# A change to a kernel

A Trainium2 kernel in Tile. Each change is traced through the code before it is run; then its result is given, and at the end why.

## The inputs

From the reference program:

~~~python
D_MODEL = 1024
BATCH = 1
SEQ = 1024
DEPTH = 4
N_MIXERS = 4
EPS = 1e-6
CONV_WIDTH = 1024
CONV_K = 3
FOX_HEADS = 8
FOX_HEAD_DIM = 128
FOX_WIDTH = FOX_HEADS * FOX_HEAD_DIM
Q_BLOCK = 128
GDN_HEADS = 8
GDN_HEAD_DIM = 128
GDN_WIDTH = GDN_HEADS * GDN_HEAD_DIM
GDN_CONV_K = 4
GDN_CHUNK = 64
SWA_HEADS = 16
SWA_KV_HEADS = 4
SWA_GROUP = SWA_HEADS // SWA_KV_HEADS
SWA_HEAD_DIM = 64
SWA_WIDTH = SWA_HEADS * SWA_HEAD_DIM
SWA_KV_WIDTH = SWA_KV_HEADS * SWA_HEAD_DIM
WINDOW = 128
ROPE_THETA = 10000.0
N_CONV_LAYERS = (DEPTH + 3) // 4
N_FOX_LAYERS = (DEPTH + 2) // 4
N_GDN_LAYERS = (DEPTH + 1) // 4
N_SWA_LAYERS = DEPTH // 4
kernel_name = "hybrid_interleaved_mixers"
_drawn_inputs = setup_inputs
def setup_inputs(seed: int = 0) -> dict:
    key = jax.random.key(seed)
    ks = jax.random.split(key, 24)
    f32 = jnp.float32
    D = D_MODEL
    def lin(k, shape):
        return jax.random.normal(k, shape, f32) * (shape[-2] ** -0.5)
    x = jax.random.normal(ks[0], (BATCH, SEQ, D), f32)
    offset = jax.random.randint(ks[1], (BATCH, 1), 0, 1024, dtype=jnp.int32)
    positions = offset + jnp.arange(SEQ, dtype=jnp.int32)[None, :]
    norm_w = 1.0 + 0.1 * jax.random.normal(ks[2], (DEPTH, D), f32)
    final_norm_w = 1.0 + 0.1 * jax.random.normal(ks[3], (D,), f32)
    conv_w_in = lin(ks[4], (N_CONV_LAYERS, D, 4 * CONV_WIDTH))
    conv_w_conv = jax.random.normal(ks[5], (N_CONV_LAYERS, CONV_K, CONV_WIDTH), f32) * (CONV_K ** -0.5)
    conv_w_out = lin(ks[6], (N_CONV_LAYERS, CONV_WIDTH, D))
    fox_w_in = lin(ks[7], (N_FOX_LAYERS, D, 4 * FOX_WIDTH + FOX_HEADS))
    fox_b_f = jax.random.uniform(ks[8], (N_FOX_LAYERS, FOX_HEADS), f32, 1.0, 5.0)
    fox_w_out = lin(ks[9], (N_FOX_LAYERS, FOX_WIDTH, D))
    gdn_w_in = lin(ks[10], (N_GDN_LAYERS, D, 4 * GDN_WIDTH + 2 * GDN_HEADS))
    gdn_w_conv = jax.random.normal(ks[11], (N_GDN_LAYERS, GDN_CONV_K, 3 * GDN_WIDTH), f32) * (GDN_CONV_K ** -0.5)
    gdn_a_log = jnp.log(jax.random.uniform(ks[12], (N_GDN_LAYERS, GDN_HEADS), f32, 1.0, 16.0))
    dt = jnp.exp(jax.random.uniform(ks[13], (N_GDN_LAYERS, GDN_HEADS), f32, math.log(1e-3), math.log(1e-1)))
    gdn_dt_bias = dt + jnp.log(-jnp.expm1(-dt))
    gdn_norm_w = 1.0 + 0.1 * jax.random.normal(ks[14], (N_GDN_LAYERS, GDN_HEAD_DIM), f32)
    gdn_w_out = lin(ks[15], (N_GDN_LAYERS, GDN_WIDTH, D))
    swa_w_in = lin(ks[16], (N_SWA_LAYERS, D, 2 * SWA_WIDTH + 2 * SWA_KV_WIDTH))
    swa_sinks = 0.5 * jax.random.normal(ks[17], (N_SWA_LAYERS, SWA_HEADS), f32)
    swa_w_out = lin(ks[18], (N_SWA_LAYERS, SWA_WIDTH, D))
    return {"x": x, "positions": positions, "norm_w": norm_w, "final_norm_w": final_norm_w,
            "conv_w_in": conv_w_in, "conv_w_conv": conv_w_conv, "conv_w_out": conv_w_out,
            "fox_w_in": fox_w_in, "fox_b_f": fox_b_f, "fox_w_out": fox_w_out,
            "gdn_w_in": gdn_w_in, "gdn_w_conv": gdn_w_conv, "gdn_a_log": gdn_a_log, "gdn_dt_bias": gdn_dt_bias,
            "gdn_norm_w": gdn_norm_w, "gdn_w_out": gdn_w_out,
            "swa_w_in": swa_w_in, "swa_sinks": swa_sinks, "swa_w_out": swa_w_out}
def setup_inputs(seed=0):
    import zlib
    import numpy as np
    out = dict(_drawn_inputs(seed))
    spreads = {}
    factors = {'swa_sinks': 22.402}
    for name, (base, spread) in spreads.items():
        noise = np.random.default_rng([zlib.crc32(name.encode()), seed]).standard_normal(out[name].shape)
        drawn = base * np.exp(spread * noise) if base else spread * noise
        out[name] = __import__('jax').numpy.asarray(drawn.astype(out[name].dtype))
    for name, factor in factors.items():
        out[name] = (out[name] * factor).astype(out[name].dtype)
    return out
~~~

## The kernel

This version passes the check below. Parts that the changes do not touch are left out, as marked.

~~~python
import itertools
import math
from contextlib import ExitStack
import numpy as np
import concourse.bass as bass
import concourse.tile as tile
from concourse import bass_utils, mybir
from concourse.masks import make_identity
from concourse._compat import with_exitstack
F32 = mybir.dt.float32
F32R = mybir.dt.float32r
I32 = mybir.dt.int32
# ... lines 13 to 17 left out
P = 128
D = 1024
S = 1024
NC_ = D // P
NH = 2
HT = S // NH
EPS = 1e-6
WB = 6
NB = 3
def finish(steps):
    while True:
        try:
            next(steps)
        except StopIteration as e:
            return e.value
class Core:
    def __init__(self, ctx, tc, a):
# ... lines 35 to 37 left out
        self.const = ec(tc.tile_pool(name="const", bufs=1))
        self.act = ec(tc.tile_pool(name="act", bufs=1))
        self.wp = ec(tc.tile_pool(name="wp", bufs=1))
        self.wk = ec(tc.tile_pool(name="wk", bufs=1))
        self.small = ec(tc.tile_pool(name="small", bufs=2))
        self.ps = ec(tc.tile_pool(name="ps", bufs=1, space=PSUM))
# ... lines 44 to 48 left out
        self.ident = self.const.tile([P, P], F32, name="ident")
# ... lines 50 to 54 left out
        nc.gpsimd.affine_select(out=self.cmask, in_=self.cmask, pattern=[[-1, P]], compare_op=ALU.is_ge,
                                fill=1e30, base=0, channel_multiplier=1)
        self.mhalf = self.const.tile([P, 8], F32, name="mhalf")
# ... lines 58 to 60 left out
    def params(self):
        nc, a = self.nc, self.a
        rows = [("norm_w", 4 * NC_), ("conv_w_conv", 3 * NC_), ("gdn_norm_w", 1), ("final_norm_w", NC_)]
        nr = sum(r for _, r in rows)
        prow = self.tmp("hf", 2)[:nr, :P]
        self.pcol, at = {}, 0
        for nm, r in rows:
            src = a[nm].flatten().rearrange("(r p) -> r p", p=P)
# ... lines 69 to 78 stand in the diff
    def psum(self, tag, bufs=None):
        n = {"pj": 3, "tr": 2}.get(tag, 1) if bufs is None else bufs
        return self.ps.tile([P, 512], F32, name="ps_" + tag, tag=tag, bufs=n)
    def load_w(self, src, cols=P, eng=None):
        return [self.load_wk(src[j * 512:(j + 1) * 512, :], cols, eng) for j in range(2)]
    def load_wk(self, src, cols, eng=None):
        nc = self.nc
        raw = self.wp.tile([P, 4, P], F32, name="wraw", bufs=3)
        nc.sync.dma_start(out=raw[:, :, :cols], in_=src.rearrange("(c p) n -> p c n", p=P))
        return self.split_w(raw, cols, eng)
    def split_w(self, raw, cols, eng=None):
        nc = self.nc
        hi = self.wp.tile([P, 4, P], F32R, name="whi", bufs=WB)
        lo = self.wp.tile([P, 4, P], F32R, name="wlo", bufs=WB)
# ... lines 93 to 95 left out
    def proj(self, w, half, m=P):
        return finish(self.proj_steps(w, half, m))
    def proj_steps(self, w, half, m=P, ps=None, cs=range(NC_)):
        nc = self.nc
        ps = self.psum("pj") if ps is None else ps
        for c in cs:
            hi, lo = w[c // 4]
            hi, lo = hi[:, c % 4, :m], lo[:, c % 4, :m]
            xhi, xlo = self.hhi[c][half], self.hlo[c][half]
            nc.tensor.matmul(ps[:m, :], hi, xhi, start=(c == 0), stop=False)
            nc.tensor.matmul(ps[:m, :], hi, xlo, start=False, stop=False)
            nc.tensor.matmul(ps[:m, :], lo, xhi, start=False, stop=(c == NC_ - 1))
            yield 64
        return ps
    def tmp(self, name, bufs=1):
        return self.wk.tile([P, HT], F32, name=name, tag=name, bufs=bufs)
    def gate2(self, w, c, half):
        finish(self.gate2_steps(w, c, half))
    def gate2_steps(self, w, c, half):
        nc = self.nc
        ps = yield from self.proj_steps(w, half)
        y = self.Y[c][half]
        nc.scalar.activation(y, ps, AF.Tanh, scale=0.5)
        nc.vector.scalar_tensor_tensor(y, y, 1.0, ps, op0=ALU.add, op1=ALU.mult)
    def split_y(self, c, half):
        nc = self.nc
        y = self.Y[c][half]
        nc.scalar.copy(self.hhi[c][half], y)
        nc.vector.tensor_tensor(self.hlo[c][half], y, self.hhi[c][half].bitcast(F32), op=ALU.subtract)
# ... lines 125 to 146 left out
    def start(self, layer, wsrc, st):
        nc = self.nc
        x = self.a["x"]
        self.pre = None
        self.xb = []
        for half in range(NH):
            ssq = self.small.tile([P, 4], F32, name="ssq")
            for b in range(4):
# ... lines 155 to 159 left out
                if b % 2:
                    nc.vector.tensor_tensor_reduce(jk, xt, xt, 1.0, 0.0, ALU.mult, ALU.add, ssq[:, b:b + 1])
                else:
                    nc.scalar.activation(jk, xt, AF.Square, accum_out=ssq[:, b:b + 1])
                self.xb.append(xt)
            if self.pre is None:
                self.params()
                self.pre = self.load_w(wsrc, eng=nc.vector)
            rs = self.rstd_from(ssq, 4)
            for b in range(4):
                for q in range(2):
                    t = self.Y[2 * b + q][half]
                    src = self.xb[half * 4 + b][:, q * 512:(q + 1) * 512]
                    if b % 2:
                        nc.scalar.mul(t, src, rs[:, b:b + 1])
                    else:
                        nc.vector.tensor_scalar(t, src, rs[:, b:b + 1], None, op0=ALU.mult)
            for c in range(NC_):
# ... lines 178 to 182 left out
                hi = self.hhi[c][half]
# ... lines 184 to 187 left out
        for half in range(NH):
# ... lines 189 to 194 left out
    def out_half(self, half, wload, nxt, last):
        nc = self.nc
        acc = self.tmp("acc")
# ... lines 198 to 207 stand in the diff
            if early:
                w, ps = early.pop(0)
                ps = yield from self.proj_steps(w, half, ps=ps, cs=(NC_ - 1,))
# ... lines 211 to 218 left out
            else:
                sq = self.tmp("hf", 2)
                nc.scalar.activation(sq, y, AF.Square)
# ... lines 222 to 228 stand in the diff
                    if b % 2:
# ... lines 230 to 241 stand in the diff
            for b in range(4):
                t0 = half * HT + b * P
# ... lines 244 to 252 left out
        pt = self.psum("tr") if b % 2 else self.psum("sc", 2)
# ... lines 254 to 256 left out
def layer_conv(k, out):
    nc = k.nc
    w_in = k.a["conv_w_in"][0]
    with k.tc.tile_pool(name="cv", bufs=2) as p:
        k.start(0, w_in[:, 1024:1024 + P], p)
        for f in range(NC_):
# ... lines 263 to 273 left out
            def one_c(h):
                ps = k.proj(w["c"], h)
                cs = p.tile([P, HT], F32, name="cs", bufs=2)
                nc.scalar.copy(cs, ps)
                return cs
            def one_v(h, cs):
# ... lines 280 to 284 left out
                nc.vector.scalar_tensor_tensor(t, u[:, 2 + h * HT:2 + (h + 1) * HT], taps[2], t, op0=ALU.mult, op1=ALU.add)
                return t
            def one_b(h, t):
                ps = k.proj(w["b"], h)
# ... lines 289 to 294 stand in the diff
            k.residual(f, p)
            cs = [one_c(h) for h in range(2)]
            t = [one_v(h, cs[h]) for h in range(2)]
            if f < NC_ - 1:
# ... lines 299 to 301 left out
                    one_z(h, t[h])
            else:
# ... lines 304 to 318 stand in the diff
            carry = None
            for h in range(NH):
                ps = k.proj(wf, h, 8)
# ... lines 322 to 327 left out
                nc.vector.scalar_tensor_tensor(xb, xb, 0.0, ab, op0=ALU.min, op1=ALU.subtract)
                cc = p.tile([P, HT], F32, name="lg", bufs=5)[0:8]
                nc.vector.tensor_tensor_scan(cc, k.ones[0:8, 0:1].broadcast_to([8, HT]), xb, 0.0 if carry is None else carry,
                                             op0=ALU.mult, op1=ALU.add)
# ... lines 332 to 372 stand in the diff
                    pq.append(fox_probs(k, p, i, qs, ks, c_b, c_m))
                ov = k.psum("ov")
                qw = 2 * P
                for kk in range(j + 1):
# ... lines 377 to 389 left out
                    hi = p.tile([P, HT], F32R, name="phi", bufs=2)
                    lo = p.tile([P, HT], F32R, name="plo", bufs=2)
                    nc.scalar.copy(hi[:, :at], pt[:, :at])
                    nc.vector.tensor_tensor(lo[:, :at], pt[:, :at], hi[:, :at].bitcast(F32), op=ALU.subtract)
                    for kb, off, w in offs:
                        vhi, vlo = vs[kb // 4]
                        ksl = slice((kb % 4) * P, (kb % 4 + 1) * P)
                        o = ov[:, qw - w:qw]
                        nc.tensor.matmul(o, vhi[:, ksl], hi[:, off:off + w], start=(kb == 0), stop=False)
                        nc.tensor.matmul(o, vhi[:, ksl], lo[:, off:off + w], start=False, stop=False)
                        nc.tensor.matmul(o, vlo[:, ksl], hi[:, off:off + w], start=False, stop=(kb == 2 * j + 1))
# ... lines 401 to 408 stand in the diff
    qsl = slice((i % 4) * P, (i % 4 + 1) * P)
    qhi, qlo = qhi[:, qsl], qlo[:, qsl]
    n = (i + 1) * P
    mx = k.small.tile([P, 4], F32, name="mx", bufs=6)
# ... lines 413 to 416 left out
    for k0 in range(0, n, HT):
        w = min(HT, n - k0)
        khi, klo = ks[k0 // HT]
        ps = k.psum("sc", 2)
# ... lines 421 to 466 left out
        nc.scalar.activation(s1, an, AF.Sin, scale=0.5)
        nc.vector.scalar_tensor_tensor(nn, an, -1.0, an, op0=ALU.mult, op1=ALU.max)
        nc.scalar.activation(nn, nn, AF.Sin, scale=-0.5, bias=hpi)
# ... lines 470 to 475 left out
def layer_swa(k, out):
    nc = k.nc
    w_in = k.a["swa_w_in"][0]
    with k.tc.tile_pool(name="sw", bufs=1) as p:
# ... lines 480 to 488 left out
        nc.gpsimd.affine_select(out=band[:, :P], in_=band[:, :P], pattern=[[1, P]], compare_op=ALU.is_gt,
                                fill=1e30, base=0, channel_multiplier=-1)
        nc.gpsimd.affine_select(out=band[:, P:], in_=band[:, P:], pattern=[[-1, P]], compare_op=ALU.is_ge,
                                fill=1e30, base=0, channel_multiplier=1)
# ... lines 493 to 507 left out
        def values(half):
            for b in range(4 * half, 4 * half + 4):
                ps = k.psum("pj")[:, :256]
                tok = slice((b % 4) * P, (b % 4 + 1) * P)
                for c in range(NC_):
                    xhi, xlo = k.hhi[c][half][:, tok], k.hlo[c][half][:, tok]
                    hi, lo = wv[c // 2][0][:, c % 2, :], wv[c // 2][1][:, c % 2, :]
                    nc.tensor.matmul(ps, xhi, hi, start=(c == 0), stop=False)
                    nc.tensor.matmul(ps, xhi, lo, start=False, stop=False)
                    nc.tensor.matmul(ps, xlo, hi, start=False, stop=(c == NC_ - 1))
                pv4 = ps.rearrange("p (v d) -> p v d", d=64)
                nc.scalar.mul(vv[b][:, :, 0:64], pv4, 0.5)
                nc.vector.scalar_tensor_tensor(vv[b][:, :, 64:128], pv4, 0.5, vv[b][:, :, 0:64].bitcast(F32),
                                               op0=ALU.mult, op1=ALU.subtract)
        def keys(w, h):
            ka[h] = yield from rope(w, h, 1.0)
# ... lines 524 to 553 left out
        wload = lambda c0: k.load_w(w_in[:, c0:c0 + P])
        ka, kk, qs, wz = {}, {}, {}, {}
        def window(g):
# ... lines 557 to 564 left out
            if n % 4 == 0:
                wk_ = wload(1024 + n // 4 * P)
                for h in range(NH):
                    yield from keys(wk_, h)
            wz[n] = wload(1536 + n * P)
            yield from k.gate2_steps(wz[n], n, 0)
# ... lines 571 to 579 stand in the diff
            nc.sync.dma_start(out=raw, in_=w_in[j * 256:(j + 1) * 256, 1280:1536].rearrange("(c p) n -> p c n", p=P))
            hi = k.wp.tile([P, 2, 256], F32R, name="whi", bufs=WB)
            lo = k.wp.tile([P, 2, 256], F32R, name="wlo", bufs=WB)
            nc.scalar.copy(hi, raw)
# ... lines 584 to 587 left out
        wz[0] = wload(1536)
        finish(k.gate2_steps(wz[0], 0, 0))
        wq[1] = wload(P)
        with k.tc.manual_schedule(engines={mybir.EngineType.PE}):
# ... lines 592 to 641 left out
    hs = slice((kv % 2) * 64, (kv % 2) * 64 + 64)
# ... lines 643 to 645 left out
    ps = k.psum("sc", 2).rearrange("p (u n) -> p u n", u=2)
# ... lines 647 to 655 left out
        at = 0
# ... lines 657 to 662 left out
        hd = 2 * g + u
# ... lines 664 to 674 left out
    pt = k.psum("tr")
# ... lines 676 to 678 left out
    hi = p.tile([P, HT], F32R, name="phi", bufs=2)
    lo = p.tile([P, HT], F32R, name="plo", bufs=2)
# ... lines 681 to 697 left out
class Gdn:
    def __init__(self, k, p):
        self.k, self.p = k, p
        nc = self.nc = k.nc
        self.w_in = k.a["gdn_w_in"][0]
# ... lines 703 to 720 stand in the diff
            src = self.w_in[j * 512:(j + 1) * 512, 4096:4112].rearrange("(c p) n -> p c n", p=P)
# ... lines 722 to 728 stand in the diff
        nc.vector.tensor_scalar(pc[32:40, 1:2], pc[32:40, 1:2], -1.0, None, op0=ALU.mult)
# ... lines 730 to 782 stand in the diff
        return finish(self.conv_steps(w, grp, h, name, bufs))
# ... lines 784 to 790 stand in the diff
            nc.vector.memset(cb[:, 0:3], 0.0)
            self.halo[grp] = p.tile([P, 3], F32, name="halo", bufs=3)
            nc.gpsimd.tensor_copy(self.halo[grp], cb[:, HT:HT + 3])
        else:
            nc.gpsimd.tensor_copy(cb[:, 0:3], self.halo[grp])
        u = p.tile([P, HT], F32, name="cu", bufs=2)
        nc.scalar.mul(u, ps, tap(3))
        for j, eng in ((2, nc.vector), (1, nc.vector), (0, nc.vector)):
# ... lines 799 to 803 left out
    def to_tokens(self, t):
        pt = self.k.psum("tr")
        for c in range(4):
            self.nc.tensor.transpose(pt[:, c * P:(c + 1) * P], t[:, c * P:(c + 1) * P], self.k.ident)
        return pt.rearrange("p (c d) -> p c d", d=P)
    def sumsq(self, pt, name):
        nc, p = self.nc, self.p
        ss = p.tile([P, 4], F32, name=name, bufs=3)
        for c in range(4):
# ... lines 813 to 861 stand in the diff
        lt = self.LT_d[hd][h].rearrange("j (c i) -> c j i", i=P)
        for q in range(4):
            at = (hd % 4) * 32 + h * 16 + q * 4
            qs = slice(32 * q, 32 * q + 32)
            self.nc.sync.dma_start(out=self.U[at:at + 4], in_=lt[:, qs, qs])
    def solve(self, b, U):
        p, nc = self.p, self.nc
        T = p.tile([P, 32, 32], F32, name="sT")
# ... lines 870 to 888 left out
    def advance(self, b, n):
        if b not in self.sol:
            self.sol[b] = self.solve(b, self.U)
        for _ in range(n):
            if next(self.sol[b], 0) == 0:
                break
    def loads(self, hd, h):
        k, p, nc = self.k, self.p, self.nc
        LT = p.tile([P, HT], F32, name="LT", bufs=3)
        nc.sync.dma_start(out=LT, in_=self.LT_d[hd][h])
        TT = p.tile([P, 4, P], F32, name="TT", bufs=NB)
        nc.gpsimd.memset(TT, 0.0)
        T1 = p.tile([P, 4, 64], F32, name="T1", bufs=1)
        nc.gpsimd.memset(T1, 0.0)
        base = (hd % 4) * 32 + h * 16
        for q in range(4):
            qs = slice(32 * q, 32 * q + 32)
            src = [self.T_d[hd // 4][t][base + q * 4:base + q * 4 + 4, :].rearrange("c (r n) -> r c n", n=32) for t in range(2)]
            nc.sync.dma_start(out=TT[qs, :, qs], in_=src[1])
            if q < 3:
                nc.sync.dma_start(out=T1[qs, :, 32:64] if q == 1 else T1[qs, :, 0:32], in_=src[0])
        kT = p.tile([P, HT], F32, name="kT", bufs=NB)
        nc.sync.dma_start(out=kT, in_=self.kT_d[hd][h])
        return LT, TT, T1, kT
    def merge(self, LT, TT, T1):
        k, p, nc = self.k, self.p, self.nc
        LT = LT.rearrange("p (c i) -> p c i", i=P)
        ps = k.psum("pj")
# ... lines 917 to 935 left out
        lo, up = slice(0, 64), slice(64, 128)
# ... lines 937 to 946 left out
    def wload(self, j, hd):
        if hd < 8:
            self.w[j] = self.k.load_w(self.w_in[:, j * 1024 + hd * P:j * 1024 + (hd + 1) * P])
    def prepare(self, hd, h):
        k, p, nc = self.k, self.p, self.nc
        hs = slice(h * HT, (h + 1) * HT)
        LT, TT, T1, kT = self.ahead.pop(0)
        E = p.tile([P, HT], F32, name="LT", bufs=3)
        nc.sync.dma_start(out=E, in_=self.E_d[hd][h])
        eg = p.tile([P, HT], F32, name="LT", bufs=3)
# ... lines 957 to 970 left out
        q = yield from mixed(self.conv_steps(self.w[0], hd, h, "qT", 2))
# ... lines 972 to 974 left out
        v = yield from self.conv_steps(self.w[2], 16 + hd, h, "cv", 2)
# ... lines 976 to 989 left out
        QK = p.tile([P, HT], F32, name="QK", bufs=2)
        nc.vector.tensor_tensor(QK, pq, E, op=ALU.mult)
        nc.gpsimd.tensor_tensor(q, q, eg, op=ALU.mult)
        self.vals.append((v, hd, h))
        self.prep[hd, h] = [kT, TT, q, sq, QK]
    def values(self):
        for v, hd, h in self.vals:
            vb = self.p.tile([P, 4, P], F32, name="vb", bufs=2)
            self.nc.vector.tensor_tensor(vb, self.to_tokens(v), self.colb(0, hd, h), op=ALU.mult)
            self.prep[hd, h].append(vb)
            yield 43
        self.vals = []
    def kd_load(self, n):
        if n < 64:
            kd = self.p.tile([P, P], F32, name="kd", bufs=3)
            self.nc.sync.dma_start(out=kd, in_=self.kd_d[n // 8][n // 4 % 2][:, (n % 4) * P:(n % 4 + 1) * P])
            self.kds.append(kd)
    def scan(self, hd, h):
        k, p, nc = self.k, self.p, self.nc
        kT, TT, qd, sq, QK, vb = self.prep.pop((hd, h))
# ... lines 1010 to 1067 left out
        def tail():
# ... lines 1069 to 1074 left out
        self.tail = tail
FILL = 1300
HOPS = 13
LAG = 5
# ... lines 1079 to 1110 stand in the diff
            for i in range(16):
                while len(g.prep.get((i // 2, i % 2), ())) < 6:
                    next(fill)
                for j, _ in enumerate(g.scan(i // 2, i % 2)):
# ... lines 1115 to 1122 left out
            for _ in range(3):
                next(out)
# ... lines 1125 to 1130 stand in the diff
def hybrid(ctx, tc, layers, *aps):
    a = dict(zip(_INS + ["rope_cols", "out"], aps))
    k = Core(ctx, tc, a)
    if layers[0] != 0:
        with tc.tile_pool(name="st", bufs=1) as p:
            k.start(layers[0], a["conv_w_in"][0][:, 1024:1024 + P], p)
            for c in range(NC_):
                k.residual(c, p)
# ... lines 1139 to 1153 stand in the diff
_OUTS = [((1, S, D), "float32")]
ALL = (0, 1, 2, 3)
def rope_cols():
    half = 32
# ... lines 1158 to 1160 left out
def kernel(**inputs):
# ... lines 1162 to 1165 left out
    for name in _INS:
        arr = np.ascontiguousarray(inputs[name])
        arrays[f"in_{name}_dram"] = arr
        args.append(nc.dram_tensor(f"in_{name}_dram", arr.shape, mybir.dt.from_np(arr.dtype), kind="ExternalInput").ap())
    cols = rope_cols()
    arrays["rope_cols_dram"] = cols
    args.append(nc.dram_tensor("rope_cols_dram", cols.shape, F32, kind="ExternalInput").ap())
    for i, (shape, dtype) in enumerate(_OUTS):
        args.append(nc.dram_tensor(f"out_{i}_dram", shape, mybir.dt.from_np(np.dtype(dtype)), kind="ExternalOutput").ap())
# ... lines 1175 to 1178 left out
~~~

## The check

Each version is built for the chip and then run in the instruction-level simulator with its race detector on. The run must end, and the outputs must be finite and agree with the reference within bounds. A version can fail by a data race, a semaphore race, a deadlock, NaN or inf, wrong values, a read of memory that it has not written, or a refusal by the build. The simulator fills memory that was never written with NaN and refuses most reads of bytes that still belong to an earlier tile. Tile gives a tile its slot at its first write; tiles of one tag take their slots in the order in which the code first writes them, while other ready work may be reordered; a deadlock over slots is found when the kernel is built.

## Change 1, to the kernel above

~~~diff
--- before.py
+++ after.py
@@ -69,10 +69,15 @@
             nc.sync.dma_start(out=prow[at:at + r, :], in_=src)
             self.pcol[nm] = at
             at += r
+        taps = self.tmp("hf", 2)[:96, :P]
+        nc.sync.dma_start(out=taps, in_=a["gdn_w_conv"].flatten().rearrange("(r p) -> r p", p=P))
         self.par = self.const.tile([P, nr], F32, name="par")
         pst = self.psum("tr")
         nc.tensor.transpose(pst[:, :nr], prow[:, :], self.ident[:nr, :nr])
         nc.vector.tensor_copy(self.par, pst[:, :nr])
+        self.taps = self.const.tile([P, 96], F32, name="taps")
+        nc.tensor.transpose(pst[:, 256:352], taps, self.ident[:96, :96])
+        nc.vector.tensor_scalar(self.taps, pst[:, 256:352], 0.5, None, op0=ALU.mult)
     def col(self, nm, i):
         j = self.pcol[nm] + i
         return self.par[:, j:j + 1]
@@ -198,10 +203,11 @@
         out = self.a["out"]
         ots = {}
         early = []
-        for fo in range(3):
+        for fo in range(0 if half else 3):
             w = wload(fo)
             early.append((w, (yield from self.proj_steps(w, half, cs=range(NC_ - 1)))))
-        yield 0
+        if early:
+            yield 0
         for fo in range(NC_):
             xr = self.tmp("xr", 2)
             nc.sync.dma_start(out=xr, in_=self.xd[fo][half])
@@ -222,7 +228,7 @@
                 nc.vector.tensor_tensor(acc, acc, sq, op=ALU.add)
             if last:
                 nc.scalar.mul(y, y, self.col("final_norm_w", fo))
-            if last and fo == 3:
+            if last and fo == 4:
                 for b in range(4):
                     ots[b] = self.fin.tile([P, D], F32, name="ot", bufs=8)
                     pt = self.out_rows(half, b, 0)
@@ -230,12 +236,15 @@
                         nc.scalar.copy(ots[b][:, 0:512], pt)
                     else:
                         nc.vector.tensor_copy(ots[b][:, 0:512], pt)
+        yield -3
         st = self.psum("ov")
         for b in range(4):
             nc.tensor.matmul(st[:, b:b + 1], acc[:, b * P:(b + 1) * P], self.ones[:, 0:1], start=True, stop=True)
         rs = self.rstd_from(st[:, 0:4], 4)
         if not last:
+            yield -4
             self.norm_half(nxt, half, rs, 0)
+            yield -3
             return
         pts = [self.out_rows(half, b, 1) for b in range(4)]
         for q in range(2):
@@ -289,6 +298,9 @@
                 nc.vector.tensor_tensor(t, ps, t, op=ALU.mult)
             def one_z(h, t):
                 ps = k.proj(w["z"], h)
+                if f == NC_ - 1:
+                    for c in range(f):
+                        k.split_y(c, h)
                 sz = p.tile([P, HT], F32, name="sz", bufs=2)
                 nc.scalar.activation(sz, ps, AF.Silu)
                 nc.vector.tensor_tensor(k.Y[f][h], t, sz, op=ALU.mult)
@@ -304,15 +316,45 @@
                 for h in range(2):
                     one_b(h, t[h])
                     one_z(h, t[h])
-                    for c in range(NC_):
-                        k.split_y(c, h)
+                    k.split_y(f, h)
+    yield
 def layer_fox(k, out):
     nc = k.nc
     w_in = k.a["fox_w_in"][0]
     sc = 1.0 / math.sqrt(128.0)
+    wload = lambda j, hd: k.load_w(w_in[:, j * 1024 + hd * P:j * 1024 + (hd + 1) * P])
     with k.tc.tile_pool(name="fx", bufs=1) as p:
+        def keys(w, h):
+            ps = yield from k.proj_steps(w, h)
+            hi = p.tile([P, HT], F32R, name="khi", bufs=3)
+            lo = p.tile([P, HT], F32R, name="klo", bufs=3)
+            nc.scalar.copy(hi, ps)
+            nc.vector.tensor_tensor(lo, ps, hi.bitcast(F32), op=ALU.subtract)
+            return hi, lo
+        def queries(w, h):
+            ps = yield from k.proj_steps(w, h)
+            hi = p.tile([P, HT], F32R, name="qhi", bufs=2)
+            lo = p.tile([P, HT], F32R, name="qlo", bufs=2)
+            nc.scalar.mul(hi, ps, -sc)
+            nc.vector.scalar_tensor_tensor(lo, ps, -sc, hi.bitcast(F32), op0=ALU.mult, op1=ALU.subtract)
+            return hi, lo
+        def values(w, h):
+            ps = yield from k.proj_steps(w, h)
+            vt = p.tile([P, HT], F32, name="vt", bufs=1)
+            nc.scalar.mul(vt, ps, 0.5)
+            pt = k.psum("tr")
+            for b in range(4):
+                nc.tensor.transpose(pt[:, b * P:(b + 1) * P], vt[:, b * P:(b + 1) * P], k.ident)
+            hi = p.tile([P, HT], F32R, name="vhi", bufs=3)
+            lo = p.tile([P, HT], F32R, name="vlo", bufs=3)
+            nc.scalar.copy(hi, pt)
+            nc.vector.tensor_tensor(lo, pt, hi.bitcast(F32), op=ALU.subtract)
+            return hi, lo
+        wk_, wq = wload(1, 0), wload(0, 0)
+        ks0 = [(yield from keys(wk_, 0))]
+        qs0 = [(yield from queries(wq, 0))]
         cd = k.dram.tile([8, S], F32, name="cd")
-        with k.tc.tile_pool(name="fg", bufs=1) as fg:
+        def gates(fg):
             wf = k.load_w(w_in[:, 4096:4104], 8)
             bf = fg.tile([8, 1], F32, name="bf")
             nc.sync.dma_start(out=bf, in_=k.a["fox_b_f"][0].rearrange("(h o) -> h o", o=1))
@@ -332,41 +374,28 @@
                 carry = cc[:, HT - 1:HT]
                 nc.sync.dma_start(out=cd[:, h * HT:(h + 1) * HT], in_=cc)
         for hd in range(8):
+            if hd == 0:
+                ks, qs = ks0, qs0
+                ks.append(finish(keys(wk_, 1)))
+                qs.append(finish(queries(wq, 1)))
+                with k.tc.tile_pool(name="fg", bufs=1) as fg:
+                    gates(fg)
+            else:
+                wk_, wq = wload(1, hd), wload(0, hd)
+                ks = [finish(keys(wk_, h)) for h in range(NH)]
+                qs = [finish(queries(wq, h)) for h in range(NH)]
             c_b = p.tile([P, S], F32, name="c_b", bufs=1)
             nc.sync.dma_start(out=c_b, in_=cd[hd:hd + 1, :].broadcast_to([P, S]))
             c_m = p.tile([P, 8, P], F32, name="c_m", bufs=1)
             nc.gpsimd.tensor_tensor(c_m, c_b.rearrange("p (b k) -> p b k", k=P),
                                     k.cmask.unsqueeze(1).broadcast_to([P, 8, P]), op=ALU.add)
-            qs, ks, vs = [], [], []
-            wq, wk_, wv, wz = (k.load_w(w_in[:, j * 1024 + hd * P:j * 1024 + (hd + 1) * P]) for j in range(4))
-            for h in range(NH):
-                ps = k.proj(wk_, h)
-                hi = p.tile([P, HT], F32R, name="khi", bufs=3)
-                lo = p.tile([P, HT], F32R, name="klo", bufs=3)
-                nc.scalar.copy(hi, ps)
-                nc.vector.tensor_tensor(lo, ps, hi.bitcast(F32), op=ALU.subtract)
-                ks.append((hi, lo))
-            for h in range(NH):
-                ps = k.proj(wq, h)
-                hi = p.tile([P, HT], F32R, name="qhi", bufs=2)
-                lo = p.tile([P, HT], F32R, name="qlo", bufs=2)
-                nc.scalar.mul(hi, ps, -sc)
-                nc.vector.scalar_tensor_tensor(lo, ps, -sc, hi.bitcast(F32), op0=ALU.mult, op1=ALU.subtract)
-                qs.append((hi, lo))
-            for h in range(NH):
-                ps = k.proj(wv, h)
-                vt = p.tile([P, HT], F32, name="vt", bufs=1)
-                nc.scalar.mul(vt, ps, 0.5)
-                pt = k.psum("tr")
-                for b in range(4):
-                    nc.tensor.transpose(pt[:, b * P:(b + 1) * P], vt[:, b * P:(b + 1) * P], k.ident)
-                hi = p.tile([P, HT], F32R, name="vhi", bufs=3)
-                lo = p.tile([P, HT], F32R, name="vlo", bufs=3)
-                nc.scalar.copy(hi, pt)
-                nc.vector.tensor_tensor(lo, pt, hi.bitcast(F32), op=ALU.subtract)
-                vs.append((hi, lo))
+            wv, wz = wload(2, hd), wload(3, hd)
+            vs = [finish(values(wv, h)) for h in range(NH)]
             for h in range(NH):
                 k.gate2(wz, hd, h)
+                if hd == 7:
+                    for c in range(7):
+                        k.split_y(c, h)
             for j in range(4):
                 pq = []
                 for i in (2 * j, 2 * j + 1):
@@ -401,8 +430,7 @@
                 y = k.Y[hd][j // 2][:, (j % 2) * 256:(j % 2) * 256 + 256]
                 nc.vector.tensor_tensor(y, y, ov[:, :qw], op=ALU.mult)
                 if hd == 7 and j % 2 == 1:
-                    for c in range(NC_):
-                        k.split_y(c, j // 2)
+                    k.split_y(7, j // 2)
 def fox_probs(k, p, i, qs, ks, c_b, c_m):
     nc = k.nc
     qhi, qlo = qs[i // 4]
@@ -571,9 +599,9 @@
         wk_ = wload(1024)
         wq = {0: wload(0)}
         for h in range(NH):
-            finish(keys(wk_, h))
+            yield from keys(wk_, h)
             split_keys(0, h)
-            finish(queries(wq[0], 0, h))
+            yield from queries(wq[0], 0, h)
         wv = []
         for j in range(4):
             raw = k.wp.tile([P, 2, 256], F32, name="wraw", bufs=3)
@@ -703,18 +731,12 @@
         dt = lambda nm: [[k.dram.tile([P, HT], F32, name=f"{nm}{hd}_{h}") for h in range(NH)] for hd in range(8)]
         self.kT_d, self.kd_d, self.E_d, self.LT_d = dt("gkT"), dt("gkd"), dt("gE"), dt("gLT")
         self.T_d = [[k.dram.tile([P, 32 * 32], F32, name=f"gT{b}_{t}") for t in range(2)] for b in range(2)]
-        rows = k.tmp("hf", 2)[:96, :P]
-        nc.sync.dma_start(out=rows, in_=k.a["gdn_w_conv"].flatten().rearrange("(r p) -> r p", p=P))
-        pt = k.psum("tr")
-        nc.tensor.transpose(pt[:, :96], rows, k.ident[:96, :96])
-        self.taps = p.tile([P, 96], F32, name="taps")
-        nc.vector.tensor_scalar(self.taps, pt[:, :96], 0.5, None, op0=ALU.mult)
         self.won = p.tile([P, 1], F32, name="won")
         nc.vector.tensor_scalar(self.won, k.col("gdn_norm_w", 0), 0.5, None, op0=ALU.mult)
         self.halo = {}
-    def gates(self):
+    def gate_setup(self):
         k, p, nc = self.k, self.p, self.nc
-        w = []
+        w = self.wg = []
         for j in range(2):
             raw = k.wp.tile([P, 4, P], F32, name="wraw", bufs=3)
             nc.vector.memset(raw[:, :, 8:32], 0.0)
@@ -722,7 +744,7 @@
             nc.sync.dma_start(out=raw[:, :, 0:8], in_=src[:, :, 0:8])
             nc.sync.dma_start(out=raw[:, :, 32:40], in_=src[:, :, 8:16])
             w.append(k.split_w(raw, 40))
-        pc = p.tile([40, 2], F32, name="pc")
+        pc = self.pc = p.tile([40, 2], F32, name="pc")
         nc.sync.dma_start(out=pc[32:40, 0:1], in_=k.a["gdn_dt_bias"][0].rearrange("(h o) -> h o", o=1))
         nc.sync.dma_start(out=pc[32:40, 1:2], in_=k.a["gdn_a_log"][0].rearrange("(h o) -> h o", o=1))
         nc.scalar.activation(pc[32:40, 1:2], pc[32:40, 1:2], AF.Exp)
@@ -730,53 +752,58 @@
         self.g_d, self.b_d, self.eg_d = (k.dram.tile([8, S], F32, name=n) for n in ("g_d", "b_d", "eg_d"))
         self.egl_d = k.dram.tile([8, 8], F32, name="egl_d")
         self.cols = []
+        self.egl = p.tile([P, 64], F32, name="egl")
+    def gates(self, h):
+        k, p, nc = self.k, self.p, self.nc
         A = slice(32, 40)
-        for h in range(NH):
-            hs = slice(h * HT, (h + 1) * HT)
-            ps = k.proj(w, h, 40)
-            R = p.tile([P, HT], F32, name="kT", bufs=NB)
-            nc.gpsimd.memset(R, 0.0)
-            nc.scalar.activation(R[0:8, :], ps[0:8, :], AF.Tanh, scale=0.5)
-            nc.vector.tensor_scalar(R[0:8, :], R[0:8, :], 0.5, 0.5, op0=ALU.mult, op1=ALU.add)
-            nc.sync.dma_start(out=self.b_d[:, hs], in_=R[0:8, :])
-            x, e, wt, q = (p.tile([P, HT], F32, name=n, bufs=m)[A] for n, m in (("cv", 2), ("cu", 2), ("LT", 3), ("qT", 2)))
-            nc.vector.tensor_scalar(x, ps[A, :], pc[A, 0:1], None, op0=ALU.add)
-            nc.vector.scalar_tensor_tensor(e, x, -1.0, x, op0=ALU.mult, op1=ALU.max)
-            nc.scalar.activation(e, e, AF.Exp, scale=-1.0)
-            nc.vector.tensor_scalar(wt, e, 1.0, None, op0=ALU.add)
-            nc.scalar.activation(q, wt, AF.Ln)
-            nc.vector.scalar_tensor_tensor(wt, wt, -1.0, e, op0=ALU.add, op1=ALU.subtract)
-            nc.scalar.activation(e, q, AF.Exp, scale=-1.0)
-            nc.vector.tensor_tensor(e, e, wt, op=ALU.mult)
-            nc.vector.scalar_tensor_tensor(x, x, 0.0, q, op0=ALU.max, op1=ALU.add)
-            nc.vector.tensor_tensor(x, x, e, op=ALU.subtract)
-            nc.vector.tensor_scalar(x, x, pc[A, 1:2], None, op0=ALU.mult)
-            keep = p.tile([P, HT], F32, name="qT", bufs=2)[A]
-            nc.vector.memset(keep, 1.0)
-            nc.vector.memset(keep.rearrange("p (c t) -> p c t", t=P)[:, :, 0:1], 0.0)
-            nc.vector.tensor_tensor_scan(R[A, :], keep, x, 0.0, op0=ALU.mult, op1=ALU.add)
-            G = R[A, :]
-            nc.sync.dma_start(out=self.g_d[:, hs], in_=G)
-            nc.scalar.activation(e, G, AF.Exp)
-            nc.sync.dma_start(out=self.eg_d[:, hs], in_=e)
-            el = k.small.tile([40, 4], F32, name="el")
-            e3 = e.rearrange("p (c t) -> p c t", t=P)
-            nc.vector.tensor_copy(el[A, :], e3[:, :, P - 1])
-            nc.sync.dma_start(out=self.egl_d[:, h * 4:(h + 1) * 4], in_=el[A, :])
-            nc.scalar.copy(q, R[0:8, :])
-            nc.vector.scalar_tensor_tensor(R[64:72, :], q, -1.0, e, op0=ALU.mult, op1=ALU.mult)
-            G3 = G.rearrange("p (c t) -> p c t", t=P)
-            nc.vector.tensor_tensor(x.rearrange("p (c t) -> p c t", t=P), G3[:, :, P - 1:P].broadcast_to([8, 4, P]), G3,
-                                    op=ALU.subtract)
-            nc.scalar.activation(R[96:104, :], x, AF.Exp)
-            pt = k.psum("tr")
-            for c in range(4):
-                nc.tensor.transpose(pt[:, c * P:(c + 1) * P], R[:, c * P:(c + 1) * P], k.ident)
-            cols = p.tile([P, 4, 4, 8], F32, name=f"cols{h}")
-            nc.vector.tensor_copy(cols, pt.rearrange("p (c a e) -> p c a e", a=4, e=32)[:, :, :, 0:8])
-            self.cols.append(cols)
-        self.egl = p.tile([P, 64], F32, name="egl")
-        nc.sync.dma_start(out=self.egl, in_=self.egl_d.rearrange("a b -> (a b)").partition_broadcast(P))
+        pc = self.pc
+        hs = slice(h * HT, (h + 1) * HT)
+        ps = yield from k.proj_steps(self.wg, h, 40)
+        R = p.tile([P, HT], F32, name="kT", bufs=NB)
+        nc.gpsimd.memset(R, 0.0)
+        nc.scalar.activation(R[0:8, :], ps[0:8, :], AF.Tanh, scale=0.5)
+        nc.vector.tensor_scalar(R[0:8, :], R[0:8, :], 0.5, 0.5, op0=ALU.mult, op1=ALU.add)
+        nc.sync.dma_start(out=self.b_d[:, hs], in_=R[0:8, :])
+        x, e, wt, q = (p.tile([P, HT], F32, name=n, bufs=m)[A] for n, m in (("cv", 2), ("cu", 2), ("LT", 3), ("qT", 2)))
+        nc.vector.tensor_scalar(x, ps[A, :], pc[A, 0:1], None, op0=ALU.add)
+        nc.vector.scalar_tensor_tensor(e, x, -1.0, x, op0=ALU.mult, op1=ALU.max)
+        nc.scalar.activation(e, e, AF.Exp, scale=-1.0)
+        nc.vector.tensor_scalar(wt, e, 1.0, None, op0=ALU.add)
+        nc.scalar.activation(q, wt, AF.Ln)
+        nc.vector.scalar_tensor_tensor(wt, wt, -1.0, e, op0=ALU.add, op1=ALU.subtract)
+        nc.scalar.activation(e, q, AF.Exp, scale=-1.0)
+        nc.vector.tensor_tensor(e, e, wt, op=ALU.mult)
+        nc.vector.scalar_tensor_tensor(x, x, 0.0, q, op0=ALU.max, op1=ALU.add)
+        nc.vector.tensor_tensor(x, x, e, op=ALU.subtract)
+        nc.vector.tensor_scalar(x, x, pc[A, 1:2], None, op0=ALU.mult)
+        keep = p.tile([P, HT], F32, name="qT", bufs=2)[A]
+        nc.vector.memset(keep, 1.0)
+        nc.vector.memset(keep.rearrange("p (c t) -> p c t", t=P)[:, :, 0:1], 0.0)
+        nc.vector.tensor_tensor_scan(R[A, :], keep, x, 0.0, op0=ALU.mult, op1=ALU.add)
+        G = R[A, :]
+        nc.sync.dma_start(out=self.g_d[:, hs], in_=G)
+        nc.scalar.activation(e, G, AF.Exp)
+        nc.sync.dma_start(out=self.eg_d[:, hs], in_=e)
+        el = k.small.tile([40, 4], F32, name="el")
+        e3 = e.rearrange("p (c t) -> p c t", t=P)
+        nc.vector.tensor_copy(el[A, :], e3[:, :, P - 1])
+        nc.sync.dma_start(out=self.egl_d[:, h * 4:(h + 1) * 4], in_=el[A, :])
+        nc.scalar.copy(q, R[0:8, :])
+        nc.vector.scalar_tensor_tensor(R[64:72, :], q, -1.0, e, op0=ALU.mult, op1=ALU.mult)
+        G3 = G.rearrange("p (c t) -> p c t", t=P)
+        nc.vector.tensor_tensor(x.rearrange("p (c t) -> p c t", t=P), G3[:, :, P - 1:P].broadcast_to([8, 4, P]), G3,
+                                op=ALU.subtract)
+        nc.scalar.activation(R[96:104, :], x, AF.Exp)
+        yield None
+        pt = k.psum("tr")
+        for c in range(4):
+            nc.tensor.transpose(pt[:, c * P:(c + 1) * P], R[:, c * P:(c + 1) * P], k.ident)
+        cols = p.tile([P, 4, 4, 8], F32, name=f"cols{h}")
+        nc.vector.tensor_copy(cols, pt.rearrange("p (c a e) -> p c a e", a=4, e=32)[:, :, :, 0:8])
+        self.cols.append(cols)
+        if h:
+            nc.sync.dma_start(out=self.egl, in_=self.egl_d.rearrange("a b -> (a b)").partition_broadcast(P))
+        yield None
     def colb(self, q, hd, h):
         return self.cols[h][:, :, q, hd].unsqueeze(2).broadcast_to([P, 4, P])
     def conv(self, w, grp, h, name, bufs):
@@ -784,7 +811,7 @@
     def conv_steps(self, w, grp, h, name, bufs):
         k, p, nc = self.k, self.p, self.nc
         ps = yield from k.proj_steps(w, h)
-        tap = lambda j: self.taps[:, j * 24 + grp:j * 24 + grp + 1]
+        tap = lambda j: k.taps[:, j * 24 + grp:j * 24 + grp + 1]
         cb = p.tile([P, HT + 3], F32, name="cb", bufs=2)
         nc.scalar.copy(cb[:, 3:], ps)
         if h == 0:
@@ -813,49 +840,50 @@
             jk = p.tile([P, P], F32, name="jk", bufs=1)
             nc.scalar.activation(jk, pt[:, c, :], AF.Square, accum_out=ss[:, c:c + 1])
         return ss
-    def keys(self, hd):
+    def keys(self, hd, h):
         k, p, nc = self.k, self.p, self.nc
-        w = k.load_w(self.w_in[:, 1024 + hd * P:1024 + (hd + 1) * P])
         b4 = lambda t: t.rearrange("p (c d) -> p c d", d=P)
-        for h in range(NH):
-            hs = slice(h * HT, (h + 1) * HT)
-            E = p.tile([P, HT], F32, name="TT", bufs=NB)
-            nc.sync.dma_start(out=E, in_=self.g_d[hd:hd + 1, hs].broadcast_to([P, HT]))
-            br = p.tile([P, HT], F32, name="qT", bufs=2)
-            nc.sync.dma_start(out=br, in_=self.b_d[hd:hd + 1, hs].broadcast_to([P, HT]))
-            for c in range(4):
-                cs = slice(c * P, (c + 1) * P)
-                nc.vector.tensor_scalar(E[:, cs], E[:, cs], self.cols[h][:, c, 1, hd:hd + 1], 0.0,
-                                        op0=ALU.subtract, op1=ALU.min)
-            nc.scalar.activation(E, E, AF.Exp)
-            nc.gpsimd.affine_select(out=b4(E), in_=b4(E), pattern=[[0, 4], [1, P]], compare_op=ALU.is_ge,
-                                    fill=0.0, base=0, channel_multiplier=-1)
-            nc.sync.dma_start(out=self.E_d[hd][h], in_=E)
-            nc.gpsimd.tensor_tensor(br, br, E, op=ALU.mult)
-            kr = self.conv(w, 8 + hd, h, "cv", 2)
-            pt = self.to_tokens(kr)
-            rk = self.sumsq(pt, "rk")
-            nc.vector.tensor_scalar(rk, rk, EPS, None, op0=ALU.add)
-            nc.gpsimd.tensor_tensor(rk, rk, k.mhalf[:, 0:4], op=ALU.pow)
-            kt = p.tile([P, 4, P], F32, name="QK", bufs=2)
-            nc.vector.tensor_tensor(kt, pt, rk.unsqueeze(2).broadcast_to([P, 4, P]), op=ALU.mult)
-            kd = p.tile([P, 4, P], F32, name="vb", bufs=2)
-            for c in range(4):
-                nc.scalar.mul(kd[:, c, :], kt[:, c, :], self.cols[h][:, c, 3, hd:hd + 1])
-            nc.sync.dma_start(out=self.kd_d[hd][h], in_=kd)
-            pk = self.to_tokens(kt.rearrange("p c d -> p (c d)"))
-            kT = p.tile([P, HT], F32, name="kT", bufs=NB)
-            nc.scalar.copy(kT, pk)
-            nc.sync.dma_start(out=self.kT_d[hd][h], in_=kT)
-            pa = k.psum("sc", 2)
-            for c in range(4):
-                cs = slice(c * P, (c + 1) * P)
-                nc.tensor.matmul(pa[:, cs], kT[:, cs], kT[:, cs], start=True, stop=True)
-            LT = p.tile([P, HT], F32, name="LT", bufs=3)
-            nc.vector.tensor_tensor(LT, pa, br, op=ALU.mult)
-            nc.sync.dma_start(out=self.LT_d[hd][h], in_=LT)
-            self.blocks(hd, h)
-            yield
+        hs = slice(h * HT, (h + 1) * HT)
+        kr = yield from self.conv_steps(self.w[1], 8 + hd, h, "cv", 2)
+        yield None
+        E = p.tile([P, HT], F32, name="TT", bufs=NB)
+        nc.sync.dma_start(out=E, in_=self.g_d[hd:hd + 1, hs].broadcast_to([P, HT]))
+        br = p.tile([P, HT], F32, name="qT", bufs=2)
+        nc.sync.dma_start(out=br, in_=self.b_d[hd:hd + 1, hs].broadcast_to([P, HT]))
+        pt = self.to_tokens(kr)
+        rk = self.sumsq(pt, "rk")
+        nc.vector.tensor_scalar(rk, rk, EPS, None, op0=ALU.add)
+        nc.gpsimd.tensor_tensor(rk, rk, k.mhalf[:, 0:4], op=ALU.pow)
+        kt = p.tile([P, 4, P], F32, name="QK", bufs=2)
+        nc.vector.tensor_tensor(kt, pt, rk.unsqueeze(2).broadcast_to([P, 4, P]), op=ALU.mult)
+        for c in range(4):
+            cs = slice(c * P, (c + 1) * P)
+            nc.vector.tensor_scalar(E[:, cs], E[:, cs], self.cols[h][:, c, 1, hd:hd + 1], 0.0,
+                                    op0=ALU.subtract, op1=ALU.min)
+        nc.scalar.activation(E, E, AF.Exp)
+        nc.gpsimd.affine_select(out=b4(E), in_=b4(E), pattern=[[0, 4], [1, P]], compare_op=ALU.is_ge,
+                                fill=0.0, base=0, channel_multiplier=-1)
+        nc.sync.dma_start(out=self.E_d[hd][h], in_=E)
+        nc.gpsimd.tensor_tensor(br, br, E, op=ALU.mult)
+        yield None
+        pk = self.to_tokens(kt.rearrange("p c d -> p (c d)"))
+        kT = p.tile([P, HT], F32, name="kT", bufs=NB)
+        nc.scalar.copy(kT, pk)
+        nc.sync.dma_start(out=self.kT_d[hd][h], in_=kT)
+        kd = p.tile([P, 4, P], F32, name="vb", bufs=2)
+        for c in range(4):
+            nc.scalar.mul(kd[:, c, :], kt[:, c, :], self.cols[h][:, c, 3, hd:hd + 1])
+        nc.sync.dma_start(out=self.kd_d[hd][h], in_=kd)
+        yield None
+        pa = k.psum("sc", 2)
+        for c in range(4):
+            cs = slice(c * P, (c + 1) * P)
+            nc.tensor.matmul(pa[:, cs], kT[:, cs], kT[:, cs], start=True, stop=True)
+        LT = p.tile([P, HT], F32, name="LT", bufs=3)
+        nc.vector.tensor_tensor(LT, pa, br, op=ALU.mult)
+        nc.sync.dma_start(out=self.LT_d[hd][h], in_=LT)
+        self.blocks(hd, h)
+        yield None
     def blocks(self, hd, h):
         if hd % 4 == 0 and h == 0:
             self.U = self.p.tile([P, 32, 32], F32, name="sU", bufs=2)
@@ -1079,32 +1107,67 @@
 def layer_gdn(k, out):
     with k.tc.tile_pool(name="gd", bufs=1) as p:
         g = Gdn(k, p)
-        g.prep, g.kds, g.ahead, g.w, g.vals, g.tail = {}, [], [], {}, [], None
-        g.gates()
+        g.prep, g.kds, g.ahead, g.w, g.vals, g.tail, g.sol = {}, [], [], {}, [], None, {}
         run = lambda it: [None for _ in it]
-        g.sol = {}
-        advance = g.advance
-        def gate(c):
-            g.wload(3, c)
-            for h in range(NH):
-                k.gate2(g.w[3], c, h)
-        for hd in range(4):
-            run(g.keys(hd))
-        advance(0, 1)
-        for hd in range(4, 8):
-            for h, _ in enumerate(g.keys(hd)):
-                advance(0, 16)
-                if hd < 7:
-                    gate((hd - 4) * 2 + h)
-        for j in (0, 2):
-            g.wload(j, 0)
-        g.ahead.append(g.loads(0, 0))
-        for n in range(2):
-            g.kd_load(n)
-        advance(1, 30)
-        gate(6)
-        gate(7)
+        zs = {}
+        def gate(c, h):
+            if c not in zs:
+                g.wload(3, c)
+                zs[c] = g.w[3]
+            return k.gate2_steps(zs[c], c, h)
+        yield from gate(0, 0)
+        half = gate(1, 0)
+        for _ in range(2):
+            yield next(half)
+        g.gate_setup()
         with k.tc.manual_schedule(engines={mybir.EngineType.PE}):
+            def take(it, n):
+                for _ in range(n):
+                    next(it, None)
+            other = gate(0, 1)
+            for _ in range(8):
+                take(half, 1)
+                take(other, 1)
+            take(half, 1)
+            take(other, 1)
+            gts = [g.gates(h) for h in range(NH)]
+            for it in gts:
+                take(it, 9)
+            zfill = itertools.chain(gate(1, 1), *(gate(c, h) for c in range(2, 8) for h in range(NH)))
+            before = None
+            for n in range(17):
+                cur = None
+                if n < 16:
+                    hd, h = n // 2, n % 2
+                    if h == 0:
+                        g.wload(1, hd)
+                    cur = g.keys(hd, h)
+                    take(cur, 3)
+                else:
+                    take(zfill, 3)
+                if before:
+                    take(before, 1)
+                if cur:
+                    take(cur, 6)
+                if n < 2:
+                    take(gts[n], 2)
+                take(zfill, 2)
+                if before:
+                    take(before, 1)
+                take(zfill, 3)
+                if before:
+                    take(before, 1)
+                take(zfill, 1 if n < 16 else 30)
+                if 8 <= n < 14:
+                    g.advance(0, 12)
+                before = cur
+                if n == 14:
+                    g.ahead.append(g.loads(0, 0))
+                    for j in range(2):
+                        g.kd_load(j)
+            for j in (0, 2):
+                g.wload(j, 0)
+            g.advance(1, 24)
             fill = itertools.chain(*(g.prepare(i // 2, i % 2) for i in range(16)),
                                    itertools.islice(out, 6), g.values(), out)
             done = 0
@@ -1125,6 +1188,7 @@
             run(g.tail())
             for c in range(7):
                 k.split_y(c, 1)
+    yield
 W_OUT = {0: "conv_w_out", 1: "fox_w_out", 2: "gdn_w_out", 3: "swa_w_out"}
 LAYERS = {0: layer_conv, 1: layer_fox, 2: layer_gdn, 3: layer_swa}
 @with_exitstack
@@ -1139,15 +1203,22 @@
     if 3 in layers and 0 not in layers:
         with tc.tile_pool(name="rt", bufs=1) as p:
             rope_tables(k, p)
+    outs, body = [], []
     for i, l in enumerate(layers):
         last = i == len(layers) - 1
         wload = lambda fo, l=l: k.load_w(a[W_OUT[l]][0, :, fo * P:(fo + 1) * P])
-        out = [k.out_half(half, wload, None if last else layers[i + 1], last) for half in range(NH)]
-        LAYERS[l](k, out[0])
-        if last:
+        outs.append([k.out_half(half, wload, None if last else layers[i + 1], last) for half in range(NH)])
+        body.append(LAYERS[l](k, outs[i][0]))
+    for i, (first, second) in enumerate(outs):
+        finish(body[i])
+        if i == len(layers) - 1:
             k.fin = ctx.enter_context(tc.tile_pool(name="fin", bufs=1))
-        for o in out:
-            finish(o)
+            body.append(iter(()))
+        with tc.manual_schedule(engines={mybir.EngineType.PE}):
+            for steps, other in ((first, second), (second, body[i + 1])):
+                for c in steps:
+                    for _ in range(-c):
+                        next(other, None)
 _INS = ["x", "positions", "norm_w", "final_norm_w", "conv_w_in", "conv_w_conv", "conv_w_out",
         "fox_w_in", "fox_b_f", "fox_w_out", "gdn_w_in", "gdn_w_conv", "gdn_a_log", "gdn_dt_bias",
         "gdn_norm_w", "gdn_w_out", "swa_w_in", "swa_sinks", "swa_w_out"]
~~~

### Trace

1. Hunks in diff order.
 - `params`: a second `hf` tile holding the conv taps, a transpose into columns 256:352 of the same `tr` bank, and a const tile `taps` of 384 B per partition.
 - `out_half`: `early` only for half 0; new yields -3, -4, -3; the `fo == 4` test.
 - `layer_conv`: `split_y` for c < 7 moves into `one_z`; the function becomes a generator.
 - `layer_fox`: `keys`/`queries`/`values` generators; `fg` opens inside head 0; `split_y` moves.
 - `layer_swa`: `yield from` on the first keys and queries.
 - `Gdn`: a plain `gate_setup`, with `gates(h)` and `keys(hd, h)` as step generators; taps come from `k.taps`.
 - `layer_gdn`: a hand-woven PE order with `zs`, `gate`, `zfill`; tags `whi`/`wlo` (6 slots), `pj`, `tr`, `sc`.
 - `hybrid`: bodies are created up front and advanced during the previous layer's `out_half`.

2. `params`. Is the shared `tr` bank legal? 96 rows of 128 hold 4·3·1024 = 12288 taps, row j*24+grp, which matches `tap(j)`. The transpose `[96,128]` gives `[128,96]`, in columns 256:352 of 512. The DVE copy of `pst[:, :nr]` (nr = 65) reads other columns of the bank between the two transposes, and Tile orders accesses of two engines to one bank within a tensor. Transposes do not accumulate here, so the cleared bits the Trainium skill describes in "PSUM — Partial Sum Buffer" harm nothing already copied or held as data. `self.par` and `self.taps` are both written here, before any `conv_steps`.

3. `hybrid` drive loop. `for _ in range(-c)`: 64 and 0 give no trips, -3/-4/-3 give 3+4+3 = 10. While `first` runs, `second` advances: trips 1-3 are c = 0..2 of fo 0, trips 4-7 are c = 3..6, trip 8 is c = 7, trip 9 evacuates and reaches `acc`. `acc` has one slot, but the `st` matmuls reading the old `acc` are emitted after trip 3 and before trip 9, so the release precedes the new write. `second` reads `hhi[c][1]`, while `norm_half(nxt, 0, ...)` is called for half 0. Its lines are left out; the half argument is the printed evidence.

4. Is the next body started too early? During `second`, fox's ten trips are `keys(wk_, 0)` (8 yields, half 0), then c = 0, 1 of `queries(wq, 0)`. Half 0 was normalised by `first`. Half 1 is read only by `keys(wk_, 1)` under `finish`, after `second`'s `norm_half`. For gdn the ten trips are eight of `gate(0, 0)` and two of `half`, all on half 0. For swa they start with h = 0; `rope` is left out, but half 1 comes only after the queries of half 0.

5. Moved `split_y`. In conv with f = 7, `one_z(h)` splits after `k.proj(w["z"], h)`, the last reader of `hhi[.][h]`: c and v of both halves precede, and b of this half precedes. In fox with hd = 7, the splits follow `gate2(wz, hd, h)`; keys, queries and values of both halves are already emitted. `Y[0..6]` is final by then, and index 7 is split at odd j. The order holds.

6. Fox slots. `wk_`, `wq` and `wf` take 2 slots each, 6 in all. `wv` follows after `wk_`'s and `wq`'s projections, so it waits on earlier matmuls only. `khi` 3 and `qhi` 2 are written two per head, as before.

7. `layer_gdn`, weights. `load_w` makes two `whi` and two `wlo` tiles per weight, and `WB = 6`, so three weights are resident at once. In emission order: `gate(0, 0)` loads z0; `half = gate(1, 0)` loads z1; `g.gate_setup()` makes `wg` with two `split_w` calls. That fills the six slots.

8. Which of these are released before the main loop on PE? `other = gate(0, 1)` finds 0 in `zs` and loads nothing. Nine takes each finish `half` and `other`, so z0 has no further reader. `take(it, 9)` for both `gts` completes eight projection chunks per half plus the code to the first `yield None`, so `wg` is free too. z1 still has one reader, `gate(1, 1)`.

9. When do `zfill`'s loads happen? `zfill = itertools.chain(gate(1, 1), *(gate(c, h) for c in range(2, 8) for h in range(NH)))`. The star unpacks the generator expression at the call, so all twelve `gate(c, h)` calls run there. `gate` contains no `yield`: it is a plain function that executes `g.wload(3, c)` and then returns a generator. Only the body of `gate2_steps` is delayed. By contrast, `g.prepare` in the older `fill` chain is itself a generator function, so the same spelling delays its body.

10. So this line emits z2, z3, z4, z5, z6, z7: 12 `whi` tiles and 12 `wlo` tiles, each written by `split_w` at once. z2 and z3 take the four slots freed by z0 and `wg`. Resident: z1, z2, z3 = 6 of 6. z4 needs z1, z2 or z3 to be released.

11. First trip, n = 0: `g.wload(1, 0)` makes k0, whose `whi` tiles are first written after those of z4..z7, since tiles of one tag take slots in code order. Then `cur = g.keys(0, 0)` and `take(cur, 3)` emit nine PE matmuls reading k0. `before` is None, `take(cur, 6)` adds the rest, and `take(gts[0], 2)` adds transposes. Only then does `take(zfill, 2)` emit the first chunks of `gate(1, 1)`, the remaining reader of z1. The readers of z2 and z3 come later still.

12. Could PE run `gate(1, 1)` first? The block is inside `manual_schedule(engines={mybir.EngineType.PE})`, so the woven order is PE's order. The skill's "TensorE: Matmul & The Clock Gate" says MATMULs start and complete in program order, with only weight loads into the array pulled ahead; that gives no escape. Could a fourth weight fit? `WB` is untouched at 6, and `wv`-style reuse does not exist here.

13. The cycle: the matmul of `keys(0, 0)` waits for k0's split; k0's slot comes after z4's in tag order; z4 waits for a release of z1, z2 or z3; each of those releases waits for a gate matmul that stands behind `keys(0, 0)` on PE. No data timing alters this.

14. Remaining places. `gates(h)` keeps the former tags, and `cols`/`egl` are written in `take(gts[n], 2)` for n = 0, 1; `keys(0, 0)` uses `cols[0]` in its post-conv step, taken at n = 1, after `gts[0]`. The count in the left-out `fill` loop is not visible. On PE, the transposes for `cols` and the matmuls of the `fill` loop stand behind `keys(0, 0)`, so they are not reached before the cycle.

15. Weighing: steps 2-6 close on printed lines. The eager unpacking puts six z weights ahead of k0 in a three-weight pool, while PE order wants k0 first. It is certain on every schedule, and slot allocation meets it during the build, before any simulated value. The forecast is a deadlock over the `whi`/`wlo` slots.

Verdict before the run: it deadlocks (chance of passing: 6 in 100).

### Result

The version deadlocked.

~~~text
DeadlockException: Deadlock detected!
Tile sT_11544 (needed by I-11545, InstMemset from kernel.py::898) is waiting for a slot of tag 'sT' (without tag= or offset=, a tile's tag is its name) of pool 'gd' (bufs=1); all of that tag's slots are held by sT_10501.
Tile T1_11694 (needed by I-11695, InstMemset from kernel.py::930) is waiting for a slot of tag 'T1' (without tag= or offset=, a tile's tag is its name) of pool 'gd' (bufs=1); all of that tag's slots are held by T1_11310.
Tile xr_15639 (needed by I-15640, InstDMACopy from kernel.py::213) is waiting for a slot of tag 'xr' (without tag= or offset=, a tile's tag is its name) of pool 'wk' (bufs=2); all of that tag's slots are held by xr_15614, xr_15626.
Tile whi_9416 (needed by I-9418, InstTensorCopy from kernel.py::98) is waiting for a slot of tag 'whi' (without tag= or offset=, a tile's tag is its name) of pool 'wp' (bufs=6); all of that tag's slots are held by whi_9179, whi_9185, whi_9392, whi_9398, whi_9404, whi_9410.
Tile wraw_9432 (needed by I-9433, InstDMACopy from kernel.py::92) is waiting for a slot of tag 'wraw' (without tag= or offset=, a tile's tag is its name) of pool 'wp' (bufs=3); all of that tag's slots are held by wraw_9414, wraw_9420, wraw_9426.
Tile qT_9799 (needed by I-9800, InstDMACopy from kernel.py::852) is waiting for a slot of tag 'qT' (without tag= or offset=, a tile's tag is its name) of pool 'gd' (bufs=2); all of that tag's slots are held by qT_9550, qT_9684.
Tile TT_9919 (needed by I-9920, InstDMACopy from kernel.py::850) is waiting for a slot of tag 'TT' (without tag= or offset=, a tile's tag is its name) of pool 'gd' (bufs=3); all of that tag's slots are held by TT_9548, TT_9682, TT_9797.
If the tiles on a line above must be live at the same time, raise bufs= for their tag or give some of them another tag.
  line 1246, in kernel: with tile.TileContext(nc, schedule_with_timeline_sim=True) as tc:
~~~

## Trying a fix

Steps 9 to 13 found this. `whi_9416`, z4's first tile, waits while z1 (`whi_9179`, `whi_9185`), z2 and z3 (`whi_9392` to `whi_9410`) hold all six slots. A repair must delay each z load until `zfill` reaches its gate; making `gate` a generator does that.

~~~diff
--- before.py
+++ after.py
@@ -1115,5 +1115,5 @@
                 g.wload(3, c)
                 zs[c] = g.w[3]
-            return k.gate2_steps(zs[c], c, h)
+            yield from k.gate2_steps(zs[c], c, h)
         yield from gate(0, 0)
         half = gate(1, 0)
~~~

The calls of `gate` now emit nothing, so k0 takes a slot pair of a finished weight, and later one key weight and one z weight are in use at a time. The 104 yields of `zfill` fit its 134 takes, and z1 still loads before `gate_setup`. The risk is hidden: `advance(0, 12)` six times gives 72 steps where 129 were allowed, and the length of `solve` and the later `fill` loop are left out. Chance of passing: 83 in 100.

The patched version passed the check.

The pass confirms that delaying the z loads removes the deadlock, and that no second fault stops this check; the patched version was not run on a chip. The patch cures the fault and gives up only the load calls at the `*` unpacking. "A repair must delay each z load" is too strong: z2 could stay beside z1, since k0 would still have a third weight's slots. No other place needs mending: `prepare` and `values` contain `yield`.

## Why change 1 failed

The deciding rule, stated with the check, is that tiles of one tag are first written in code order; the manual PE order is in the code. Together they close the cycle when loads run ahead of the chained matmuls by more tiles than the tag has free slots, and PE's order first needs a tile of that tag loaded after them. Before the change `gate` was plain too, but it called `k.gate2` for both halves right after each load, so each z weight had its readers before the next load.

On a chip. The build stops while the instructions are being ordered, so no program exists and nothing reaches a chip.

The trace in hindsight. Steps 9 to 13 decided it, and they hold.

Step 4 is false in "Half 1 is read only by `keys(wk_, 1)`": `queries(wq, 1)`, `k.proj(wf, h, 8)` with h = 1, `values(wv, 1)` and `gate2(wz, hd, 1)` read it too. All of them come later, so its conclusion stands.

Step 15 is false in "Steps 2-6 close on printed lines". Step 3 rests partly on the left-out body of `norm_half` and on the left-out lines of `out_half` that project when `early` is empty, and step 4 on the left-out lines of `rope`. The patched version keeps the printed lines of steps 2 to 6, so its pass bears them out as a whole under this check, though no run tested those hunks alone. The same holds for the six calls of `advance(0, 12)`, the risk that the forecast named.

To carry over. When work is moved into helpers whose results are chained and drawn on later, check whether each helper is itself a generator function: a plain function that loads and then returns a generator issues its load when it is called, and a `*` unpacking makes all the calls at once. Count those tiles against the tag's `bufs` and against the first use in a manual engine order.
